# A change to a kernel

A Trainium2 kernel in Tile. Each change is traced through the code before it is run; then its result is given, and at the end why.

## The inputs

From the reference program:

~~~python
D_MODEL = 1024
BATCH = 1
SEQ = 1024
DEPTH = 1
CHUNK = 64
GMLP_BLOCK = 128
GMLP_GROUPS = 4
GMLP_WIDTH = D_MODEL
GMLP_GROUP_DIM = GMLP_WIDTH // GMLP_GROUPS
SB_HEADS = 16
SB_HEAD_DIM = 64
SB_WIDTH = SB_HEADS * SB_HEAD_DIM
SB_QBLOCK = 128
D_FF = 2816
N_BRANCHES = 2
D_IN = 2 * GMLP_WIDTH + 3 * SB_WIDTH + N_BRANCHES * D_MODEL
EPS = 1e-6
kernel_name = "hybrid_gmlp_stickbreaking_macaron_block"
_drawn_inputs = setup_inputs
def setup_inputs(seed: int = 0) -> dict:
    key = jax.random.key(seed)
    ks = jax.random.split(key, 24)
    f32 = jnp.float32
    def nrm(k, shape, fan_in):
        return jax.random.normal(k, shape, f32) * (fan_in ** -0.5)
    def gain(k, shape):
        return 1.0 + 0.05 * jax.random.normal(k, shape, f32)
    L = DEPTH
    return {
        "x": jax.random.normal(ks[0], (BATCH, SEQ, D_MODEL), f32),
        "ff1_norm": gain(ks[1], (L, D_MODEL)),
        "ff1_w_gate": nrm(ks[2], (L, D_MODEL, D_FF), D_MODEL),
        "ff1_w_up": nrm(ks[3], (L, D_MODEL, D_FF), D_MODEL),
        "ff1_w_down": nrm(ks[4], (L, D_FF, D_MODEL), D_FF),
        "mix_norm": gain(ks[5], (L, D_MODEL)),
        "w_in": nrm(ks[6], (L, D_MODEL, D_IN), D_MODEL),
        "b_gate": 0.05 * jax.random.normal(ks[7], (L, N_BRANCHES * D_MODEL), f32),
        "gmlp_ln_g": gain(ks[8], (L, GMLP_GROUPS, GMLP_GROUP_DIM)),
        "gmlp_ln_b": 0.05 * jax.random.normal(ks[9], (L, GMLP_GROUPS, GMLP_GROUP_DIM), f32),
        "gmlp_w_s": nrm(ks[10], (L, GMLP_GROUPS, GMLP_BLOCK, GMLP_BLOCK), GMLP_BLOCK),
        "gmlp_b_s": 1.0 + 0.1 * jax.random.normal(ks[11], (L, GMLP_GROUPS, GMLP_BLOCK), f32),
        "w_branch_a": nrm(ks[12], (L, GMLP_WIDTH, D_MODEL), GMLP_WIDTH),
        "w_branch_b": nrm(ks[13], (L, SB_WIDTH, D_MODEL), SB_WIDTH),
        "w_out": nrm(ks[14], (L, D_MODEL, D_MODEL), D_MODEL),
        "ff2_norm": gain(ks[15], (L, D_MODEL)),
        "ff2_w_gate": nrm(ks[16], (L, D_MODEL, D_FF), D_MODEL),
        "ff2_w_up": nrm(ks[17], (L, D_MODEL, D_FF), D_MODEL),
        "ff2_w_down": nrm(ks[18], (L, D_FF, D_MODEL), D_FF),
        "final_norm": gain(ks[19], (D_MODEL,)),
    }
def setup_inputs(seed=0):
    import zlib
    import numpy as np
    out = dict(_drawn_inputs(seed))
    spreads = {}
    factors = {'b_gate': 5.74, 'gmlp_ln_g': 4.546, 'gmlp_ln_b': 4.081, 'ff2_norm': 3.284}
    for name, (base, spread) in spreads.items():
        noise = np.random.default_rng([zlib.crc32(name.encode()), seed]).standard_normal(out[name].shape)
        drawn = base * np.exp(spread * noise) if base else spread * noise
        out[name] = __import__('jax').numpy.asarray(drawn.astype(out[name].dtype))
    for name, factor in factors.items():
        out[name] = (out[name] * factor).astype(out[name].dtype)
    return out
~~~

## The kernel

This version passes the check below. Parts that the changes do not touch are left out, as marked.

~~~python
from contextlib import ExitStack
import concourse.bass as bass
import concourse.tile as tile
from concourse import mybir
from concourse.masks import make_identity
F32 = mybir.dt.float32
F32R = mybir.dt.float32r
AF = mybir.ActivationFunctionType
ALU = mybir.AluOpType
PSUM = bass.MemoryType.PSUM
P = 128
S = 1024
D = 1024
DFF = 2816
NK = D // P
NT = S // P
HALF = 512
NHEAD = 16
HD = 64
EPS = 1e-6
XNF, XNB = 7, 5
GAT = 4
KPB, BTB, WTB, DVB = 3, 6, 3, 4
FCH = 2
C_U, C_V, C_Q, C_K, C_VV, C_GA, C_GB = 0, 1024, 2048, 3072, 4096, 5120, 6144
class Kernel:
    def __init__(self, ctx, tc, a, out):
        self.tc, self.nc, self.a, self.out, self.ctx = tc, tc.nc, a, out, ctx
        pool = lambda name, bufs, **k: ctx.enter_context(tc.tile_pool(name=name, bufs=bufs, **k))
        self.dram = pool("dram", 1, space=bass.MemoryType.DRAM)
        self.const = pool("const", 1)
        self.hp = pool("hp", 4)
        self.wp = pool("wp", 1, reuse_waits="tile")
    def mixer_psum(self, tag, name):
        bufs = {"p0": 3, "p1": 2, "p2": 2, "p3": 1}[tag]
        return self.ps.tile([P, HALF], F32, tag=tag, bufs=bufs, name=name)
    def load_w(self, src, a, b, early=False):
        nc = self.nc
        raw = self.wp.tile([P, 1024], F32, tag="raw", bufs=2, name="raw")
        nc.sync.dma_start(out=raw.rearrange("p (a b) -> p a b", a=a), in_=src)
        hi, lo = (self.wp.tile([P, 1024], F32R, tag="wf", bufs=6, name="wf") for _ in range(2))
        nc.scalar.copy(hi, raw)
        (nc.gpsimd if early else nc.vector).tensor_tensor(lo, raw, hi.bitcast(F32), op=ALU.subtract)
        return hi.rearrange("p (a b) -> p a b", a=a), lo.rearrange("p (a b) -> p a b", a=a)
    def load_cols(self, w, c0, kt0=0, nk=NK, n=P, early=False):
        src = w[kt0 * P:(kt0 + nk) * P, c0:c0 + n].rearrange("(k p) c -> p k c", p=P)
        return self.load_w(src, nk, n, early)
    def mm3(self, ps, lh, ll, rh, rl, first, last):
        mm = self.nc.tensor.matmul
        mm(ps, lhsT=lh, rhs=rh, start=first, stop=False)
        mm(ps, lhsT=lh, rhs=rl, start=False, stop=False)
        mm(ps, lhsT=ll, rhs=rh, start=False, stop=last)
    def split(self, hi, lo, src):
        self.nc.scalar.copy(hi, src)
        self.nc.vector.tensor_tensor(lo, src, hi.bitcast(F32), op=ALU.subtract)
    def proj_t(self, tag, wh, wl, half, rhs=None):
        ps = self.psum(tag, "pj")
        for k in range(NK):
            rh, rl = rhs(k, half) if rhs else (self.h[half][part][:, k, :] for part in range(2))
            self.mm3(ps, wh[:, k, :], wl[:, k, :], rh, rl, k == 0, k == NK - 1)
        return ps
    def proj_halves(self, *ws):
        ps = [self.psum("p0", "pj") for _ in ws]
        for q in range(2):
            qs = slice(q * 256, q * 256 + 256)
            for o, (wh, wl) in zip(ps, ws):
                for k in range(NK):
                    self.mm3(o[:, qs], wh[:, k, :], wl[:, k, :], *(self.h[0][part][:, k, qs] for part in range(2)), k == 0, k == NK - 1)
        return ps
    def utile(self, name, dt=F32, shape=(P, HALF)):
        return self.up.tile(list(shape), dt, tag="u", name=name)
    def gtile(self, name, dt=F32):
        return self.gp.tile([P, HALF], dt, tag="v", bufs=8, name=name)
    def rstd(self, x2, sq):
        nc = self.nc
        ss = self.np_.tile([P, 2], F32, tag="ss", bufs=2, name="ss")
        for i in range(2):
            nc.scalar.activation(sq, x2[i], AF.Square, accum_out=ss[:, i:i + 1])
        r = self.np_.tile([P, 2], F32, tag="rs", bufs=2, name="rs")
        nc.vector.tensor_scalar(r[:, 0:1], ss[:, 0:1], ss[:, 1:2], 1.0 / D, op0=ALU.add, op1=ALU.mult)
        nc.vector.tensor_scalar(r[:, 0:1], r[:, 0:1], EPS, None, op0=ALU.add)
        nc.gpsimd.tensor_tensor(r[:, 1:2], r[:, 0:1], self.neghalf, op=ALU.pow)
        return r[:, 1:2]
    def normed(self, x, gain, tiles, offload, sq=None):
        nc = self.nc
        far = [i for i in range(2) if i >= 2 - offload]
        for i in far:
            nc.gpsimd.tensor_tensor(tiles[i], x[i], gain[i], op=ALU.mult)
        r = self.rstd(x, sq if offload == 2 else tiles[0])
        for i in range(2):
            if i in far:
                nc.scalar.activation(tiles[i], tiles[i], AF.Copy, scale=r)
            else:
                nc.vector.scalar_tensor_tensor(tiles[i], x[i], r, gain[i], op0=ALU.mult, op1=ALU.mult)
    def gain(self, g):
        t = [self.utile("gain") for _ in range(2)]
        for i in range(2):
            self.nc.sync.dma_start(out=t[i], in_=g[i * HALF:(i + 1) * HALF].partition_broadcast(P))
        return t
    def new_h(self):
        return [[self.hp.tile([P, NK, HALF], F32R, tag="h", name=f"h{half}{part}") for part in range(2)] for half in range(2)]
    def norm_t(self, x, t, gain, h):
        half, c = t // 4, (t % 4) * P
        xns = [self.np_.tile([P, HALF], F32, tag="xn", bufs=XNF, name="xn") for _ in range(2)]
        self.normed(x, gain, xns, 1)
        def finish():
            for i, ps in enumerate(self.transposed(xns)):
                o = [h[half][part][:, i * 4:i * 4 + 4, c:c + P] for part in range(2)]
                self.split(o[0], o[1], ps.rearrange("p (k c) -> p k c", k=4))
        return finish
    def form(self, pool, tag, bufs, src, sub=None):
        f = pool.tile([P, 2, HALF], F32R, tag=tag, bufs=bufs, name=tag)
        self.nc.scalar.copy(f[:, 0, :], src)
        (sub or self.nc.vector.tensor_tensor)(f[:, 1, :], src, f[:, 0, :].bitcast(F32), op=ALU.subtract)
        return f
    def sums(self, tile, a11, a12, a21, a22):
        tt = self.nc.vector.tensor_tensor
        s1, s2, s3, s4 = (tile() for _ in range(4))
        tt(s1, a21, a22, op=ALU.add)
        tt(s2, s1, a11, op=ALU.subtract)
        tt(s3, a11, a21, op=ALU.subtract)
        tt(s4, a12, s2, op=ALU.subtract)
        return s1, s2, s3, s4
    def mm3f(self, ps, lh, ll, rh, rl, first, last):
        mm = self.nc.tensor.matmul
        mm(ps, lhsT=lh, rhs=rh, start=first, stop=False, skip_group_check=True)
        mm(ps, lhsT=lh, rhs=rl, start=False, stop=False, skip_group_check=True)
        mm(ps, lhsT=ll, rhs=rh, start=False, stop=last, skip_group_check=True)
    def transposed(self, xn):
        ps = []
        for i in range(2):
            p = self.psum("p2", "nt")
            for k in range(4):
                self.nc.tensor.transpose(p[:, k * P:(k + 1) * P], xn[i][:, k * P:(k + 1) * P], self.ident)
            ps.append(p)
        return ps
    def put(self, form, t, src, sub):
        c = (t % 4) * P
        hi, lo = form[:, :, 0, c:c + P], form[:, :, 1, c:c + P]
        r3 = src.rearrange("p (k c) -> p k c", k=4)
        self.nc.scalar.copy(hi, r3)
        sub(lo, r3, hi.bitcast(F32), op=ALU.subtract)
    def first_forms(self):
        return {n: self.hp.tile([P, 4, 2, HALF], F32R, tag="h", name=n) for n in ("B11", "B21", "T1", "T2")}
    def held(self, T, name, t):
        return T[name][:, :, 0, (t % 4) * P:(t % 4 + 1) * P].bitcast(F32)
    def lo_forms(self, t, xn, T):
        for name, hold, n in zip(("B11", "B21"), ("T1", "T2"), self.transposed(xn)):
            self.put(T[name], t, n, self.nc.vector.tensor_tensor)
            c = (t % 4) * P
            hi, lo = (T[name][:, :, part, c:c + P].bitcast(F32) for part in range(2))
            self.nc.gpsimd.tensor_tensor(self.held(T, hold, t).bitcast(F32R), hi, lo, op=ALU.add)
    def hi_forms(self, t, xn, T, tmp):
        tt, pt = self.nc.vector.tensor_tensor, self.nc.gpsimd.tensor_tensor
        n = self.transposed(xn)
        b11, b21 = self.held(T, "T1", t), self.held(T, "T2", t)
        r3 = lambda y: y.rearrange("p (k c) -> p k c", k=4)
        t1, t2, t3, t4 = (tmp("t", 4) for _ in range(4))
        tt(r3(t1), r3(n[0]), b11, op=ALU.subtract)
        tt(t2, n[1], t1, op=ALU.subtract)
        self.put(T["B22"], t, n[1], tt)
        tt(r3(t3), r3(t2), b11, op=ALU.subtract)
        self.put(T["T1"], t, t1, tt)
        tt(r3(t4), r3(t2), b21, op=ALU.subtract)
        self.put(T["T2"], t, t2, tt)
        self.put(T["T4"], t, t4, pt)
        self.put(T["T3"], t, t3, tt)
    def ffn(self, xsrc, gain_src, wg, wu, wd, before, after, T=None):
        nc, tc, tt = self.nc, self.tc, self.nc.vector.tensor_tensor
        nff, nj, nhead = DFF // P, DFF // P // 2, 4
        ready = T is not None
        scratch = {n: self.dram.tile([nj * P, D], F32, name=f"{self.stage}_{n}") for n in ("a11a12", "s2s1", "s3s4", "a22t4", "t2t1", "t3")}
        def dst(n, j, i=None):
            cs = slice(0, D) if i is None else slice(i * HALF, (i + 1) * HALF)
            return scratch[n][j * P:(j + 1) * P, cs]
        cut = lambda y: [y[:, i * HALF:(i + 1) * HALF] for i in range(2)]
        with ExitStack() as outer:
            fps = outer.enter_context(tc.tile_pool(name="fps", bufs=8, space=PSUM, reuse_waits="tile"))
            self.psum = lambda tag, name: fps.tile([P, HALF], F32, tag="ps", name=name)
            bp = outer.enter_context(tc.tile_pool(name="bp", bufs=1, reuse_waits="tile"))
            count = {"raw": 0, "wf": 0}
            def rawt():
                count["raw"] += 1
                own = count["raw"] % 2 == 0
                return (bp if own else self.wp).tile([P, D], F32, tag="raw", bufs=2, name="raw")
            def wform(src, sub=None):
                count["wf"] += 1
                own = count["wf"] % 4 == 0
                return self.form(bp if own else self.wp, "wf", 2 if own else 6, src, sub)
            with tc.tile_pool(name="tp", bufs=3, reuse_waits="tile") as tp, tc.tile_pool(name="pg", bufs=1, reuse_waits="tile") as pg:
                T = T or self.first_forms()
                T.update({n: tp.tile([P, 4, 2, HALF], F32R, tag="h", name=n) for n in ("T3", "T4", "B22")})
                def weights(w, f):
                    r = rawt()
                    nc.sync.dma_start(out=r.rearrange("p (k c) -> p k c", k=NK), in_=w[:, f * P:(f + 1) * P].rearrange("(k p) c -> p k c", p=P))
                    return cut(r)
                def passes(ps, f, right, first, last=True, cs=slice(0, HALF)):
                    for k in range(4):
                        ks = slice(k * P, (k + 1) * P)
                        self.mm3f(ps[:, cs], f[:, 0, ks], f[:, 1, ks], T[right][:, k, 0, cs], T[right][:, k, 1, cs], first and k == 0, last and k == 3)
                def product(ps, src, right, first, last=True):
                    passes(ps, wform(src), right, first, last)
                def head(f, sub=None):
                    gate = weights(wg, f)
                    return [gate, [wform(g, sub) for g in gate], self.psum("ps", "pb"), None]
                def head_part(h, cs=slice(0, HALF)):
                    first = cs.start == 0
                    h[3] = h[3] or self.psum("ps", "pa")
                    passes(h[2], h[1][0], "B11", first, True, cs)
                    passes(h[3], h[1][1], "B21", first, True, cs)
                def head_end(h):
                    gate, _, b, a = h
                    glo = pg.tile([P, HALF], F32, tag="glo", bufs=4, name="glo")
                    nc.scalar.copy(glo, b)
                    tt(glo, a, glo, op=ALU.add)
                    return gate, b, glo
                with tc.tile_pool(name="pre", bufs=1, reuse_waits="tile") as pre, tc.manual_schedule(engines={mybir.EngineType.PE, mybir.EngineType.SP}):
                    tmp = lambda tag, bufs: pre.tile([P, HALF], F32, tag=tag, bufs=bufs, name=tag)
                    self.np_ = pre
                    gain = pre.tile([P, D], F32, tag="gain", name="gain")
                    x, heads = {}, {}
                    def load(t):
                        x[t] = pre.tile([P, D], F32, tag="xr", bufs=3, name="xr")
                        nc.sync.dma_start(out=x[t], in_=xsrc[t * P:(t + 1) * P, :])
                    def norm(t):
                        xn = [tmp("xn", 4) for _ in range(2)]
                        self.normed(cut(x[t]), cut(gain), xn, 1 if t < 4 else 2, tmp("sq", 1) if t >= 4 else None)
                        return xn
                    pool = nc.gpsimd.tensor_tensor
                    q = [slice(i * 256, (i + 1) * 256) for i in range(2)]
                    full = lambda f: heads.update({f: head_end(heads[f])})
                    if ready:
                        heads[0], heads[1] = head(0, pool), head(1, pool)
                        nc.sync.dma_start(out=gain, in_=gain_src.partition_broadcast(P))
                        for t in (4, 5, 6):
                            load(t)
                        work = {4: 0, 5: 1, 6: 2, 7: 3}
                    else:
                        load(0)
                        nc.sync.dma_start(out=gain, in_=gain_src.partition_broadcast(P))
                        load(1), load(2)
                        heads[0] = head(0, pool)
                        load(3)
                        heads[1] = head(1, pool)
                        self.lo_forms(0, norm(0), T)
                        self.lo_forms(1, norm(1), T)
                        head_part(heads[0], q[0])
                        load(4)
                        self.lo_forms(2, norm(2), T)
                        head_part(heads[1], q[0])
                        load(5)
                        self.lo_forms(3, norm(3), T)
                        load(6)
                        for f in range(2):
                            head_part(heads[f], q[1])
                            full(f)
                        work = {5: 2, 6: 3}
                    for t in range(4, NT):
                        xn = norm(t)
                        if t in work:
                            f = work[t]
                            if f not in heads:
                                heads[f] = head(f, pool)
                            head_part(heads[f])
                            full(f)
                        if t == 4:
                            load(7)
                        self.hi_forms(t, xn, T, tmp)
                with tc.tile_pool(name="pa", bufs=1, reuse_waits="tile") as pa:
                    tile = lambda tag, bufs: pa.tile([P, HALF], F32, tag=tag, bufs=bufs, name=tag)
                    def gated(g, u):
                        s = tile("gs", 2)
                        nc.scalar.activation(s, g, AF.Sigmoid)
                        nc.vector.scalar_tensor_tensor(s, g, 0.5, s, op0=ALU.mult, op1=ALU.mult)
                        tt(u, u, s, op=ALU.mult)
                        return u
                    def tail(f, gate, b, glo):
                        a11, a12 = weights(wg, f) if f < nhead else gate
                        a21, a22 = weights(wu, f)
                        s1, s2, s3, s4 = self.sums(lambda: tile("ws", 3), a11, a12, a21, a22)
                        product(b, s2, "T2", False)
                        w = tile("pe", 3)
                        nc.scalar.copy(w, b)
                        d = self.psum("ps", "pd")
                        product(d, s1, "T1", True)
                        product(b, s3, "T3", False)
                        v = tile("pe", 3)
                        nc.scalar.copy(v, b)
                        e = self.psum("ps", "pe")
                        product(e, a22, "T4", True)
                        uhi, ulo = tile("act", 5), tile("act", 5)
                        tt(uhi, d, v, op=ALU.add)
                        product(d, s4, "B22", False)
                        tt(ulo, v, e, op=ALU.subtract)
                        lo = gated(glo, ulo)
                        tt(w, d, w, op=ALU.add)
                        return lo, gated(w, uhi)
                    def pairs():
                        return [pa.tile([P, D], F32, tag="as", bufs=3, name="as") for _ in range(2)]
                    def left_sums(j, a11, a12, a21, a22):
                        s21, s34 = pairs()
                        self.sums(iter((s21[:, HALF:], s21[:, :HALF], s34[:, :HALF], s34[:, HALF:])).__next__, a11, a12, a21, a22)
                        for n, i, y in (("a11a12", 0, a11), ("a11a12", 1, a12), ("a22t4", 0, a22), ("s2s1", None, s21), ("s3s4", None, s34)):
                            nc.sync.dma_start(out=dst(n, j, i), in_=y)
                    def right_sums(j):
                        r = [rawt() for _ in range(2)]
                        for i in range(2):
                            nc.sync.dma_start(out=r[i], in_=wd[(2 * j + i) * P:(2 * j + i + 1) * P, :])
                        (b11, b12), (b21, b22) = cut(r[0]), cut(r[1])
                        t21, t34 = pairs()
                        (t2, t1), (t3, t4) = cut(t21), cut(t34)
                        tt(t1, b12, b11, op=ALU.subtract)
                        tt(t2, b22, t1, op=ALU.subtract)
                        tt(t3, b22, b12, op=ALU.subtract)
                        tt(t4, t2, b21, op=ALU.subtract)
                        for n, i, y in (("t2t1", None, t21), ("t3", 0, t3), ("a22t4", 1, t4)):
                            nc.sync.dma_start(out=dst(n, j, i), in_=y)
                    for f in range(nff):
                        if f not in heads:
                            heads[f] = head(f)
                            head_part(heads[f])
# ... lines 322 to 328 left out
            with tc.tile_pool(name="pb", bufs=1, reuse_waits="tile") as pb:
                self.np_ = pb
                x = [pb.tile([P, D], F32, tag="x", bufs=NT, name="x") for _ in range(NT)]
                xh = lambda t, i: x[t][:, i * HALF:(i + 1) * HALF]
                def pair(src):
                    r = rawt() if len(src) == 1 else pb.tile([P, D], F32, tag="rw", bufs=3, name="rw")
                    for i, y in enumerate(src):
                        o = r if len(src) == 1 else r[:, i * HALF:(i + 1) * HALF]
                        nc.sync.dma_start(out=o if len(y.shape) == 2 else o.rearrange("p (r c) -> p r c", r=2), in_=y)
                    return cut(r)
                def pform(j, src):
                    return wform(src) if j % 2 == 0 else self.form(pb, "pf", 8, src)
                def step(fl, fr, bank, t, first, last):
                    ts = slice(t * P, (t + 1) * P)
                    self.mm3f(bank, fl[:, 0, ts], fl[:, 1, ts], fr[:, 0, :], fr[:, 1, :], first, last)
                banks = lambda: [self.psum("ps", "pd") for _ in range(4)]
                def two(left, right, A, B, fresh):
                    for j in range(nj):
                        (la, lb), (ra, rb) = pair(left(j)), pair(right(j))
                        fs = [pform(j, y) for y in (la, ra, lb, rb)]
                        for t in range(4):
                            step(fs[0], fs[1], A[t], t, j == 0 and "A" in fresh, j == nj - 1)
                            step(fs[2], fs[3], B[t], t, j == 0 and "B" in fresh, j == nj - 1)
                A, B = banks(), banks()
# ... lines 353 to 359 left out
                B = banks()
# ... lines 361 to 366 left out
                gain = pb.tile([P, D], F32, tag="gain", name="gain")
# ... lines 368 to 371 left out
                def late(n, src):
                    return self.form(pb, "pf", 8, src) if n < 8 else self.form(bp, "wf", 2, src)
                def last(js, ts, load=True):
                    for j in js:
                        if load:
                            fs[j] = [late((j - 6) * 2 + i, y) if j >= 6 else wform(y) for i, y in enumerate(pair([dst("a22t4", j)]))]
                        for t in ts:
                            step(*fs[j], A[t], t, j == 0, j == nj - 1)
# ... lines 380 to 397 left out
    def piece(self, x, act, wds, t, i, tags):
        c = (t % 4) * P
        ps = self.psum(tags[t % 2], "pd")
        for k in range(FCH):
            ah, al = act[k]
            self.mm3(ps, ah[:, c:c + P], al[:, c:c + P], wds[i][0][:, k, :], wds[i][1][:, k, :], k == 0, k == FCH - 1)
        self.nc.vector.tensor_tensor(x[t][i], ps, x[t][i], op=ALU.add)
    def attention(self, ap, ydram):
        nc, w_in = self.nc, self.a["w_in"][0]
        def proj_v(quad):
            units = [self.load_cols(w_in, C_VV + quad * 256, kt0, 4, 256) for kt0 in (0, 4)]
            vt = []
            for t in range(NT):
# ... lines 411 to 419 left out
                v = pool.tile([P, 4, 2, HD], F32R, tag="v", bufs=8, name="v")
# ... lines 421 to 423 left out
        def proj_qk(pair):
            lo, hi = slice(0, HD), slice(HD, P)
            kl = [ap.tile([P, S], F32R, tag="kl", bufs=3, name="kl") for _ in range(2)]
            q = [ap.tile([P, S], F32R, tag="q", bufs=3, name="q") for _ in range(2)]
            kh = [ap.tile([P, S], F32R, tag="kh", bufs=3, name="kh") for _ in range(2)]
# ... lines 429 to 443 left out
        def head(hd, q, kh, kl, vt):
            hq, e = hd % 4, hd % 2
            own = slice(e * HD, e * HD + HD)
            other = slice(HD - e * HD, P - e * HD)
            for c in range(4):
                if c % 2 == 0:
                    av = self.psum("p3", "av")
                wts = []
                for b in (2 * c, 2 * c + 1):
                    kend = (b + 1) * P
                    kp = ap.tile([P, S], F32, tag="kp", bufs=KPB, name="kp")
                    bts = []
                    for s0 in range(0, kend, HALF):
                        n = min(HALF, kend - s0)
                        z = self.psum("p0", "z")
                        nc.tensor.matmul(z[:, :n], lhsT=q[:, b * P:(b + 1) * P], rhs=kh[:, s0:s0 + n], start=True, stop=False)
                        nc.tensor.matmul(z[:, :n], lhsT=q[:, b * P:(b + 1) * P], rhs=kl[:, s0:s0 + n], start=False, stop=True)
                        bt = ap.tile([P, HALF], F32, tag="bt", bufs=BTB, name="bt")
                        nc.scalar.activation(kp[:, s0:s0 + n], z[:, :n], AF.Sigmoid, scale=-(HD ** -0.5))
                        nc.scalar.activation(bt[:, :n], z[:, :n], AF.Sigmoid, scale=HD ** -0.5)
                        bts.append(bt)
                    dk = kp[:, b * P:kend]
                    db = bts[-1][:, (b % 4) * P:(b % 4 + 1) * P]
                    for d, fill in ((dk, 1.0), (db, 0.0)):
                        nc.gpsimd.affine_select(d, d, pattern=[[-1, P]], compare_op=ALU.is_gt, fill=fill, base=0, channel_multiplier=1)
                    rev = kp[:, 0:kend][:, ::-1]
                    nc.vector.tensor_tensor_scan(rev, rev, rev, 1.0, op0=ALU.mult, op1=ALU.bypass)
                    for i, bt in enumerate(bts):
                        n = min(HALF, kend - 1 - i * HALF)
                        eng = nc.vector if i == 1 and b >= DVB else nc.gpsimd
                        eng.tensor_tensor(bt[:, :n], bt[:, :n], kp[:, i * HALF + 1:i * HALF + 1 + n], op=ALU.mult)
                    wts.append(bts)
                ac = (c % 2) * 256
                for j0 in range(0, 2 * c + 2, 2):
                    diag = j0 == 2 * c
                    n = 384 if diag else 512
                    tr = self.psum("p2", "tr")
                    for jj in range(2):
                        j = j0 + jj
                        for bb in range(2):
                            if diag and jj == 1 and bb == 0:
                                continue
                            o = jj * 256 + bb * P - (P if diag and jj == 1 else 0)
                            nc.tensor.transpose(tr[:, o:o + P], wts[bb][j // 4][:, (j % 4) * P:(j % 4 + 1) * P], self.ident)
                    wt = ap.tile([P, 2, HALF], F32R, tag="wt", bufs=WTB, name="wt")
                    self.split(wt[:, 0, :n], wt[:, 1, :n], tr[:, :n])
                    for jj in range(2):
                        lhs = vt[j0 + jj][:, hq].rearrange("p t d -> p (t d)")
                        o0 = P if diag and jj == 1 else 0
                        for part in range(2):
                            nc.tensor.matmul(
                                av[:, ac + o0:ac + 256], lhsT=lhs, rhs=wt[:, part, jj * 256:jj * 256 + 256 - o0],
                                start=j0 + jj + part == 0, stop=diag and jj == 1 and part == 1,
                            )
                if c % 2 == 1:
                    cs = slice((c // 2) * HALF, (c // 2 + 1) * HALF)
                    y = ap.tile([P, HALF], F32, tag="y", bufs=1, name="y")
                    nc.scalar.copy(y[own, :], av[other, :])
                    nc.vector.tensor_tensor(y[own, :], av[own, :], y[own, :], op=ALU.add)
                    nc.sync.dma_start(out=ydram[hd * HD:(hd + 1) * HD, cs], in_=y[own, :])
# ... lines 504 to 514 left out
    def gmlp(self, bs):
        nc, a, w_in = self.nc, self.a, self.a["w_in"][0]
        def uv_part(g):
# ... lines 518 to 522 left out
            for b in range(NT):
# ... lines 524 to 531 left out
                vg = self.np_.tile([P, 256], F32, tag="xn", bufs=XNB, name="vg")
                nc.scalar.activation(vg, ps[:, :256], AF.Gelu)
                st = self.np_.tile([P, 6], F32, tag="st", bufs=2, name="st")
                nc.vector.bn_stats(st, vg)
                mv = self.np_.tile([P, 4], F32, tag="mv", bufs=2, name="mv")
# ... lines 537 to 547 left out
        def u_part(g, i, ut):
            wh, wl = self.load_cols(w_in, C_U + g * 256 + i * P)
            for half in range(2):
                ps = self.proj_t("p0", wh, wl, half)
                ut[i, half] = self.utile("ut")
                nc.scalar.activation(ut[i, half], ps, AF.Gelu)
        def mixing(g):
            raw = self.np_.tile([P, P], F32, tag="xn", bufs=XNB, name="wsraw")
            nc.sync.dma_start(out=raw, in_=a["gmlp_w_s"][0, g])
            ps = self.psum("p2", "wst")
            nc.tensor.transpose(ps[:, :P], raw, self.ident)
            wt = self.utile("wm", F32R, (P, 2, P))
            self.split(wt[:, 0, :], wt[:, 1, :], ps[:, :P])
            nc.vector.memset(wt[64:P, :, 0:64].bitcast(F32), 0.0)
            return wt
        pa = {}
        for g in range(4):
            wm = mixing(g)
            vl, ut = uv_part(g)
            ya = {}
            for half in range(2):
                for i in range(2):
                    ps = self.psum("p2", "sm")
                    for b in range(4):
                        vh, vlo = (vl[half * 4 + b][:, part, i * P:(i + 1) * P] for part in range(2))
                        self.mm3(ps[:, b * P:(b + 1) * P], vh, vlo, wm[:, 0, :], wm[:, 1, :], True, True)
                    pv = ps.rearrange("p (b t) -> p b t", b=4)
                    nc.vector.tensor_tensor(pv, pv, bs[:, g:g + 1, :].broadcast_to([P, 4, P]), op=ALU.add)
                    nc.vector.tensor_tensor(ps, ps, ut[i, half], op=ALU.mult)
                    ya[i, half] = self.utile("yah", F32R), self.utile("yal", F32R)
                    self.split(*ya[i, half], ps)
            for c in range(2):
                wh, wl = self.load_cols(a["w_branch_a"][0], c * HALF, 2 * g, 2, HALF)
                for d in range(4 * c, 4 * c + 4):
                    ds = slice((d - 4 * c) * P, (d - 4 * c + 1) * P)
                    for half in range(2):
                        ps = self.psum("p0", "pa")
                        for i in range(2):
                            self.mm3(ps, wh[:, i, ds], wl[:, i, ds], *ya[i, half], i == 0, i == 1)
                        if g == 0:
                            pa[d, half] = self.utile("pa")
                            nc.vector.tensor_copy(pa[d, half], ps)
                        else:
                            nc.vector.tensor_tensor(pa[d, half], ps, pa[d, half], op=ALU.add)
        return pa
    def run(self):
        nc, tc, a, ctx = self.nc, self.tc, self.a, self.ctx
        self.ident = self.const.tile([P, P], F32, name="ident")
        make_identity(nc, self.ident)
        self.neghalf = self.const.tile([P, 1], F32, name="neghalf")
        nc.vector.memset(self.neghalf, -0.5)
        bgate = self.const.tile([P, 16], F32, name="bgate")
        xmid = self.dram.tile([S, D], F32, name="xmid")
        xres = self.dram.tile([S, D], F32, name="xres")
        ydram = self.dram.tile([D, S], F32, name="ydram")
        w_in = a["w_in"][0]
        self.stage = "f1"
        hm = self.new_h()
        def after(t, x, gain):
            for i in range(2):
                nc.sync.dma_start(out=xmid[t * P:(t + 1) * P, i * HALF:(i + 1) * HALF], in_=x[i])
            return self.norm_t(x, t, gain, hm)
        self.ffn(a["x"][0], a["ff1_norm"][0], a["ff1_w_gate"][0], a["ff1_w_up"][0], a["ff1_w_down"][0], a["mix_norm"][0], after)
        self.h = hm
        with ExitStack() as mixer:
            pool = lambda name, bufs, **k: mixer.enter_context(tc.tile_pool(name=name, bufs=bufs, reuse_waits="tile", **k))
            self.gp, self.ps = pool("gp", 8), pool("ps", 2, space=PSUM)
            self.psum = self.mixer_psum
            T = self.mixer(xmid, xres, ydram, bgate)
        self.stage = "f2"
        def after3(t, x, gain):
            xo = [self.np_.tile([P, HALF], F32, tag="xn", bufs=XNF, name="xo") for _ in range(2)]
            self.normed(x, gain, xo, 1)
            for i in range(2):
                nc.sync.dma_start(out=self.out[0, t * P:(t + 1) * P, i * HALF:(i + 1) * HALF], in_=xo[i])
        self.ffn(xres, a["ff2_norm"][0], a["ff2_w_gate"][0], a["ff2_w_up"][0], a["ff2_w_down"][0], a["final_norm"], after3, T)
    def mixer(self, xmid, xres, ydram, bgate):
        nc, tc, a = self.nc, self.tc, self.a
        w_in = a["w_in"][0]
        nc.sync.dma_start(out=bgate, in_=a["b_gate"][0].rearrange("(c p) -> p c", p=P))
        with tc.tile_pool(name="attn", bufs=2, reuse_waits="tile") as ap:
            self.attention(ap, ydram)
        with tc.tile_pool(name="u2", bufs=42, reuse_waits="tile") as self.up, tc.tile_pool(name="np2", bufs=3, reuse_waits="tile") as self.np_:
            def gate(col, row, d, tag="p0", early=False):
                gh, gl = self.load_cols(w_in, col + d * P)
                out = []
                for half in range(2):
                    ps = self.proj_t(tag, gh, gl, half)
                    out.append(self.gtile("gate") if early else self.utile("gate"))
                    nc.scalar.activation(out[half], ps, AF.Sigmoid, bias=bgate[:, row + d:row + d + 1])
                return out
            ga = {d: gate(C_GA, 0, d, "p1", True) for d in range(GAT)}
            bs = self.utile("bs", F32, (P, 4, P))
            nc.sync.dma_start(out=bs.rearrange("p g t -> p (g t)"), in_=a["gmlp_b_s"][0].rearrange("g t -> (g t)").partition_broadcast(P))
            ma = self.gmlp(bs)
            for d in range(NK):
                g = ga.pop(d) if d in ga else gate(C_GA, 0, d, "p1", True)
                for half in range(2):
                    nc.vector.tensor_tensor(ma[d, half], ma[d, half], g[half], op=ALU.mult)
            gb = {}
            yb = [[], None]
            def load_y(k, half, hi, lo):
                raw = self.np_.tile([P, HALF], F32, tag="xn", bufs=XNB, name="yraw")
                nc.sync.dma_start(out=raw, in_=ydram[k * P:(k + 1) * P, half * HALF:(half + 1) * HALF])
                self.split(hi, lo, raw)
            for d in range(NK):
                gb[d, 0], gb[d, 1] = gate(C_GB, NK, d, "p0", d < NK // 2)
                yb[0].append((self.utile("ybh", F32R), self.utile("ybl", F32R)))
                load_y(d, 0, *yb[0][d])
            yb[1] = [self.hp.tile([P, NK, HALF], F32R, tag="h", name=f"yb{part}") for part in range(2)]
            for k in range(NK):
                load_y(k, 1, *(yb[1][part][:, k, :] for part in range(2)))
            yrhs = lambda k, half: yb[0][k] if half == 0 else (yb[1][part][:, k, :] for part in range(2))
            m = {}
            for d in range(NK):
                wh, wl = self.load_cols(a["w_branch_b"][0], d * P)
                for half in range(2):
                    ps = self.proj_t("p0", wh, wl, half, yrhs)
                    nc.vector.tensor_tensor(ps, ps, gb[d, half], op=ALU.mult)
                    nc.vector.tensor_tensor(ps, ps, ma[d, half], op=ALU.add)
                    mh, ml = self.utile("mh", F32R), (self.gtile if d < NK // 2 else self.utile)("ml", F32R)
                    self.split(mh, ml, ps)
                    m[d, half] = mh, ml
            x = [[None, None] for _ in range(NT)]
            for t in range(NT):
                for i in range(2):
                    x[t][i] = self.utile("x")
                    nc.sync.dma_start(out=x[t][i], in_=xmid[t * P:(t + 1) * P, i * HALF:(i + 1) * HALF])
            gain = self.gain(a["ff2_norm"][0])
            T = self.first_forms()
            xn = {}
            def after2(t):
                for i in range(2):
                    nc.sync.dma_start(out=xres[t * P:(t + 1) * P, i * HALF:(i + 1) * HALF], in_=x[t][i])
                if t < 4:
                    xn[t] = [self.utile("xn") for _ in range(2)]
                    self.normed(x[t], gain, xn[t], 1)
            with tc.manual_schedule(engines={mybir.EngineType.PE}):
                for half in range(2):
                    for c0 in range(0, NK, FCH):
                        wds = [self.load_cols(a["w_out"][0], i * HALF, c0, FCH, HALF) for i in range(2)]
                        ts = range(4 * half, 4 * half + 4)
                        act = [m[c0 + k, half] for k in range(FCH)]
                        if c0 + FCH < NK:
                            for i in range(2):
                                for n, t in enumerate(ts):
                                    self.piece(x, act, wds, t, i, ("p0", "p1"))
                                    if half == 1 and c0 == 0 and n % 2:
                                        self.lo_forms(2 * i + n // 2, xn[2 * i + n // 2], T)
                        else:
                            for t in ts:
                                for i in range(2):
# ... lines 700 to 702 left out
_INS = [
# ... lines 704 to 707 left out
def kernel(**inputs):
    import numpy as np
    import concourse.bacc as bacc
    from concourse.bass_utils import run_bass_kernel_spmd
    nc = bacc.Bacc("TRN2", target_bir_lowering=False, num_devices=1)
    arrays, args = {}, {}
    for name in _INS:
        v = np.ascontiguousarray(inputs[name])
        arrays[f"in_{name}_dram"] = v
        args[name] = nc.dram_tensor(f"in_{name}_dram", v.shape, mybir.dt.from_np(v.dtype), kind="ExternalInput").ap()
    out = nc.dram_tensor("out_dram", (1, S, D), F32, kind="ExternalOutput").ap()
    with tile.TileContext(nc, schedule_with_timeline_sim=True) as tc, ExitStack() as ctx:
        Kernel(ctx, tc, args, out).run()
    r = run_bass_kernel_spmd(nc, [arrays], core_ids=[0])
    return r.results[0]["out_dram"]
~~~

## The check

Each version is built for the chip and then run in the instruction-level simulator with its race detector on. The run must end, and the outputs must be finite and agree with the reference within bounds. A version can fail by a data race, a semaphore race, a deadlock, NaN or inf, wrong values, a read of memory that it has not written, or a refusal by the build. The simulator fills memory that was never written with NaN and refuses most reads of bytes that still belong to an earlier tile. Tile gives a tile its slot at its first write; tiles of one tag take their slots in the order in which the code first writes them, while other ready work may be reordered; a deadlock over slots is found when the kernel is built.

## Change 1, to the kernel above

~~~diff
--- before.py
+++ after.py
@@ -81,17 +81,12 @@
         nc.vector.tensor_scalar(r[:, 0:1], r[:, 0:1], EPS, None, op0=ALU.add)
         nc.gpsimd.tensor_tensor(r[:, 1:2], r[:, 0:1], self.neghalf, op=ALU.pow)
         return r[:, 1:2]
-    def normed(self, x, gain, tiles, offload, sq=None):
+    def normed(self, x, gain, tiles):
         nc = self.nc
-        far = [i for i in range(2) if i >= 2 - offload]
-        for i in far:
-            nc.gpsimd.tensor_tensor(tiles[i], x[i], gain[i], op=ALU.mult)
-        r = self.rstd(x, sq if offload == 2 else tiles[0])
-        for i in range(2):
-            if i in far:
-                nc.scalar.activation(tiles[i], tiles[i], AF.Copy, scale=r)
-            else:
-                nc.vector.scalar_tensor_tensor(tiles[i], x[i], r, gain[i], op0=ALU.mult, op1=ALU.mult)
+        nc.gpsimd.tensor_tensor(tiles[1], x[1], gain[1], op=ALU.mult)
+        r = self.rstd(x, tiles[0])
+        nc.vector.scalar_tensor_tensor(tiles[0], x[0], r, gain[0], op0=ALU.mult, op1=ALU.mult)
+        nc.scalar.activation(tiles[1], tiles[1], AF.Copy, scale=r)
     def gain(self, g):
         t = [self.utile("gain") for _ in range(2)]
         for i in range(2):
@@ -102,7 +97,7 @@
     def norm_t(self, x, t, gain, h):
         half, c = t // 4, (t % 4) * P
         xns = [self.np_.tile([P, HALF], F32, tag="xn", bufs=XNF, name="xn") for _ in range(2)]
-        self.normed(x, gain, xns, 1)
+        self.normed(x, gain, xns)
         def finish():
             for i, ps in enumerate(self.transposed(xns)):
                 o = [h[half][part][:, i * 4:i * 4 + 4, c:c + P] for part in range(2)]
@@ -128,10 +123,10 @@
         mm(ps, lhsT=ll, rhs=rh, start=False, stop=last, skip_group_check=True)
     def transposed(self, xn):
         ps = []
-        for i in range(2):
+        for x in xn:
             p = self.psum("p2", "nt")
             for k in range(4):
-                self.nc.tensor.transpose(p[:, k * P:(k + 1) * P], xn[i][:, k * P:(k + 1) * P], self.ident)
+                self.nc.tensor.matmul(p[:, k * P:(k + 1) * P], lhsT=x[:, k * P:(k + 1) * P], rhs=self.ident, is_transpose=True, start=k == 0, stop=True, skip_group_check=True)
             ps.append(p)
         return ps
     def put(self, form, t, src, sub):
@@ -141,30 +136,31 @@
         self.nc.scalar.copy(hi, r3)
         sub(lo, r3, hi.bitcast(F32), op=ALU.subtract)
     def first_forms(self):
-        return {n: self.hp.tile([P, 4, 2, HALF], F32R, tag="h", name=n) for n in ("B11", "B21", "T1", "T2")}
-    def held(self, T, name, t):
-        return T[name][:, :, 0, (t % 4) * P:(t % 4 + 1) * P].bitcast(F32)
+        return {n: self.hp.tile([P, 4, 2, HALF], F32R, tag="h", name=n) for n in ("B11", "B21")}
     def lo_forms(self, t, xn, T):
-        for name, hold, n in zip(("B11", "B21"), ("T1", "T2"), self.transposed(xn)):
+        for name, n in zip(("B11", "B21"), self.transposed(xn)):
             self.put(T[name], t, n, self.nc.vector.tensor_tensor)
-            c = (t % 4) * P
-            hi, lo = (T[name][:, :, part, c:c + P].bitcast(F32) for part in range(2))
-            self.nc.gpsimd.tensor_tensor(self.held(T, hold, t).bitcast(F32R), hi, lo, op=ALU.add)
+    def plus(self, ps, sign, form, t):
+        c = (t % 4) * P
+        for part in range(2):
+            self.nc.tensor.matmul(ps, lhsT=self.unit[sign], rhs=form[:, :, part, c:c + P], start=False, stop=True, skip_group_check=True)
     def hi_forms(self, t, xn, T, tmp):
-        tt, pt = self.nc.vector.tensor_tensor, self.nc.gpsimd.tensor_tensor
-        n = self.transposed(xn)
-        b11, b21 = self.held(T, "T1", t), self.held(T, "T2", t)
-        r3 = lambda y: y.rearrange("p (k c) -> p k c", k=4)
-        t1, t2, t3, t4 = (tmp("t", 4) for _ in range(4))
-        tt(r3(t1), r3(n[0]), b11, op=ALU.subtract)
-        tt(t2, n[1], t1, op=ALU.subtract)
-        self.put(T["B22"], t, n[1], tt)
-        tt(r3(t3), r3(t2), b11, op=ALU.subtract)
-        self.put(T["T1"], t, t1, tt)
-        tt(r3(t4), r3(t2), b21, op=ALU.subtract)
-        self.put(T["T2"], t, t2, tt)
-        self.put(T["T4"], t, t4, pt)
-        self.put(T["T3"], t, t3, tt)
+        tt = self.nc.vector.tensor_tensor
+        diff = tmp("diff", 2)
+        self.nc.gpsimd.tensor_tensor(diff, xn[1], xn[0], op=ALU.subtract)
+        b12, b22 = self.transposed(xn)
+        d = self.transposed([diff])[0]
+        self.put(T["B22"], t, b22, tt)
+        self.put(T["T3"], t, d, tt)
+        def second():
+            self.plus(b12, -1, T["B11"], t)
+            self.put(T["T1"], t, b12, tt)
+            self.plus(d, 1, T["B11"], t)
+            self.put(T["T2"], t, d, tt)
+        def third():
+            self.plus(d, -1, T["B21"], t)
+            self.put(T["T4"], t, d, tt)
+        return second, third
     def ffn(self, xsrc, gain_src, wg, wu, wd, before, after, T=None):
         nc, tc, tt = self.nc, self.tc, self.nc.vector.tensor_tensor
         nff, nj, nhead = DFF // P, DFF // P // 2, 4
@@ -189,7 +185,8 @@
                 return self.form(bp if own else self.wp, "wf", 2 if own else 6, src, sub)
             with tc.tile_pool(name="tp", bufs=3, reuse_waits="tile") as tp, tc.tile_pool(name="pg", bufs=1, reuse_waits="tile") as pg:
                 T = T or self.first_forms()
-                T.update({n: tp.tile([P, 4, 2, HALF], F32R, tag="h", name=n) for n in ("T3", "T4", "B22")})
+                for i, n in enumerate(("T2", "T1", "T3", "T4", "B22")):
+                    T[n] = (self.hp if i < 2 else tp).tile([P, 4, 2, HALF], F32R, tag="h", name=n)
                 def weights(w, f):
                     r = rawt()
                     nc.sync.dma_start(out=r.rearrange("p (k c) -> p k c", k=NK), in_=w[:, f * P:(f + 1) * P].rearrange("(k p) c -> p k c", p=P))
@@ -202,12 +199,13 @@
                     passes(ps, wform(src), right, first, last)
                 def head(f, sub=None):
                     gate = weights(wg, f)
-                    return [gate, [wform(g, sub) for g in gate], self.psum("ps", "pb"), None]
-                def head_part(h, cs=slice(0, HALF)):
+                    return [gate, [wform(g, sub) for g in gate], None, None]
+                def head_part(h, cs=slice(0, HALF), which=(2, 3)):
                     first = cs.start == 0
-                    h[3] = h[3] or self.psum("ps", "pa")
-                    passes(h[2], h[1][0], "B11", first, True, cs)
-                    passes(h[3], h[1][1], "B21", first, True, cs)
+                    for n, right in ((2, "B11"), (3, "B21")):
+                        if n in which:
+                            h[n] = h[n] or self.psum("ps", "pba"[n - 2:n])
+                            passes(h[n], h[1][n - 2], right, first, True, cs)
                 def head_end(h):
                     gate, _, b, a = h
                     glo = pg.tile([P, HALF], F32, tag="glo", bufs=4, name="glo")
@@ -224,7 +222,7 @@
                         nc.sync.dma_start(out=x[t], in_=xsrc[t * P:(t + 1) * P, :])
                     def norm(t):
                         xn = [tmp("xn", 4) for _ in range(2)]
-                        self.normed(cut(x[t]), cut(gain), xn, 1 if t < 4 else 2, tmp("sq", 1) if t >= 4 else None)
+                        self.normed(cut(x[t]), cut(gain), xn)
                         return xn
                     pool = nc.gpsimd.tensor_tensor
                     q = [slice(i * 256, (i + 1) * 256) for i in range(2)]
@@ -254,18 +252,26 @@
                         for f in range(2):
                             head_part(heads[f], q[1])
                             full(f)
-                        work = {5: 2, 6: 3}
+                        work = {4: 2, 5: 3}
                     for t in range(4, NT):
+                        f = work.get(t)
+                        if f is not None and f not in heads:
+                            heads[f] = head(f, pool)
                         xn = norm(t)
-                        if t in work:
-                            f = work[t]
-                            if f not in heads:
-                                heads[f] = head(f, pool)
-                            head_part(heads[f])
-                            full(f)
+                        if ready:
+                            head_part(heads[f], which=(2,))
+                        second, third = self.hi_forms(t, xn, T, tmp)
                         if t == 4:
                             load(7)
-                        self.hi_forms(t, xn, T, tmp)
+                        if f is not None:
+                            head_part(heads[f], which=(3,) if ready else (2,))
+                            if ready:
+                                full(f)
+                        second()
+                        if f is not None and not ready:
+                            head_part(heads[f], which=(3,))
+                            full(f)
+                        third()
                 with tc.tile_pool(name="pa", bufs=1, reuse_waits="tile") as pa:
                     tile = lambda tag, bufs: pa.tile([P, HALF], F32, tag=tag, bufs=bufs, name=tag)
                     def gated(g, u):
@@ -594,6 +600,9 @@
         nc, tc, a, ctx = self.nc, self.tc, self.a, self.ctx
         self.ident = self.const.tile([P, P], F32, name="ident")
         make_identity(nc, self.ident)
+        self.unit = {sign: self.const.tile([P, P], F32R, name=name) for sign, name in ((1, "plus"), (-1, "minus"))}
+        for sign, u in self.unit.items():
+            nc.vector.tensor_scalar(u, self.ident, float(sign), None, op0=ALU.mult)
         self.neghalf = self.const.tile([P, 1], F32, name="neghalf")
         nc.vector.memset(self.neghalf, -0.5)
         bgate = self.const.tile([P, 16], F32, name="bgate")
@@ -617,7 +626,7 @@
         self.stage = "f2"
         def after3(t, x, gain):
             xo = [self.np_.tile([P, HALF], F32, tag="xn", bufs=XNF, name="xo") for _ in range(2)]
-            self.normed(x, gain, xo, 1)
+            self.normed(x, gain, xo)
             for i in range(2):
                 nc.sync.dma_start(out=self.out[0, t * P:(t + 1) * P, i * HALF:(i + 1) * HALF], in_=xo[i])
         self.ffn(xres, a["ff2_norm"][0], a["ff2_w_gate"][0], a["ff2_w_up"][0], a["ff2_w_down"][0], a["final_norm"], after3, T)
@@ -681,7 +690,7 @@
                     nc.sync.dma_start(out=xres[t * P:(t + 1) * P, i * HALF:(i + 1) * HALF], in_=x[t][i])
                 if t < 4:
                     xn[t] = [self.utile("xn") for _ in range(2)]
-                    self.normed(x[t], gain, xn[t], 1)
+                    self.normed(x[t], gain, xn[t])
             with tc.manual_schedule(engines={mybir.EngineType.PE}):
                 for half in range(2):
                     for c0 in range(0, NK, FCH):
~~~

### Trace

1. Hunks in order.
- `normed`: loses `offload` and `sq`; it always takes half 1 by GpSimd and ScalarE and half 0 by VectorE.
- `norm_t`, `norm`, `after3`, `after2`: call it with three arguments.
- `transposed`: four `matmul(..., is_transpose=True, start=k == 0)` into one bank.
- `first_forms`: only B11 and B21. `held` is gone, and `lo_forms` no longer fills T1/T2.
- `plus`: new, a matmul by ±identity with `start=False`.
- `hi_forms`: three PSUM tiles, a `diff` tag of 2, and returned closures `second`, `third`. The tags `t` (4) and `sq` (1) vanish.
- `ffn`: T2 and T1 are now created here, still from `hp`; `head` takes no PSUM tile; `head_part` has `which`; `work` and the t loop are reordered.
- `run`: F32R constants `plus`, `minus`.

2. `normed`. Does a dropped argument leave a caller behind? The four printed calls all use the new form. GpSimd writes `tiles[1] = x[1]*gain[1]`. `rstd` writes its squares into `tiles[0]`, and VectorE then overwrites `tiles[0]` from `x[0]`, `r`, `gain[0]`. ScalarE scales `tiles[1]` in place. This is the old `offload=1` path line for line, and `sq` had no reader other than the old case 2.

3. `transposed`, written bits. The Trainium skill's PSUM page says a start matmul clears the bits of the whole 2 KiB bank in the quadrants it writes, and a matmul without it overwrites where the bit is clear. At k=0 all four quadrants are cleared and columns 0..127 written; k=1 finds 128..255 clear and overwrites, and so on up to k=3 at 384..511. At the end all 512 columns carry data and set bits, since that page records that an fp32 transpose sets them. Starting every k would have left only the last 128 columns set.

4. Could k=1 run ahead of k=0 in `finish`? Each `xns[i]` is last written by a single instruction, so the input of all four transposes becomes ready at once. The tile gets its slot at the first write, which is k=0, and TensorE matmuls complete in program order. Nothing printed makes a later k ready earlier.

5. Operands. `lhsT=x[:, ...]` is F32 [128,128], `rhs=self.ident` is F32 and the output F32, matching `out = in.T @ identity`. `plus` uses `self.unit[sign]`, F32R [128,128], with `form[:, :, part, c:c+P]`, F32R [128,4,128], 512 moving columns into one 512-column bank. The rhs has two free dims and `ps` one; the element counts agree and the bank limit is met. The output is 2-D while the input is 3-D, and nothing printed shows how strictly the builder compares them. Constants ±1 are exact in F32R, and `nc.vector.tensor_scalar(u, self.ident, float(sign), ...)` writes them after `make_identity`.

6. Algebra, t=4, c=0. Old: T1=b12-b11, T2=b22-T1, T3=T2-b11, T4=T2-b21. Hence T3=b22-b12. New: `diff = xn[1]-xn[0]`, so d=b22-b12=T3. `plus(b12,-1,B11)` gives b12-b11=T1. `plus(d,1,B11)` gives b22-b12+b11=T2. `plus(d,-1,B21)` gives T2-b21=T4. Both parts, hi and lo, are added, so precision stays near fp32. Columns are `(t % 4) * P`, pairing token block 4 with block 0, and block 7 with 3. All signs agree.

7. Does an accumulation overwrite a value still being read? `put(T["T3"], t, d, tt)` reads d on ScalarE and VectorE; then `plus(d, 1, ...)` writes the same tile. The accesses are traced in that order, so the framework orders the write after both reads, and again before T2 and T4. The same holds between `plus(b12,...)` and `put(T1)`.

8. PSUM slots, 8 of tag `ps`, with PE in written order. First ffn: heads 0 and 1 leave b0, b1 after `full`. t=4: b12, b22, d make 5, b2 makes 6, a2 makes 7. t=5: b0..b2 plus 3 plus b3 plus a3 is 8. t=6 and t=7: b0..b3 plus 3 is 7. Second ffn: t=4 takes b0, three, a0, or 5; t=7 takes b0..b3, three, a3, or 8. If an earlier d is not yet free, its final reader follows PE work already issued, so no cycle arises.

9. `head_part` halves. `q[1].start` is 256, so `first` is False and columns 256..511 meet bits cleared by `q[0]`. With `which=(3,)` and the default slice, `first` is True on a new bank. `"pba"[0:2]` and `[1:3]` are only names. In the second ffn, `heads[f]` at t=6 exists before `head_part`, because `head(f, pool)` moved ahead of `norm(t)`. The final f loop calls `head` then `head_part`; lines 322 to 328 are left out and not guessed at.

10. SP order. First ffn at t=4: the weight DMA of head 2, then `load(7)`, which needs the slot of x[4], released by `norm(4)`. The third raw tile is `wp`'s second slot, so it waits for nothing. wf tiles through head 3: counts 1,2,3,5,6,7 in `wp` (6 slots), 4 and 8 in `bp` (2 slots). `xn` needs 2 per t of 4 slots and `diff` 1 of 2; their readers are PE transposes already ahead.

11. `hp`, 4 slots. First ffn: B11, B21, T1, T2, with `hm` first written only in `after`. Mixer: the two yb tiles plus B11, B21 make 4, fewer demands than before. T1 and T2 of the second ffn take the yb slots, whose readers finished in `w_branch_b`. T1 is written before T2 although T2 is created first; slots follow the write. Are T1, T2 fully written before use? t=4..7 cover four column blocks, both parts.

12. Space, bytes per partition, limit about 212992. const: 512+512+512+32+64=1632. Distinct names act as distinct tags. Mixer: hp 65536, wp 32768, gp 16384, u2 86016, np2 xn 10240 plus st, mv, ss, rs 256, in all 211200; with const 212832. It fits, thinly, and gmlp is partly left out. `pb`: 65536+32768+16384 plus x 32768, rw 12288, pf 32768, gain 4096, xn 14336, ss/rs 128 is 211072, with const 212704. `pre` shrinks by 6144.

13. Engines. GpSimd touches only `xn`, `diff` and weight forms in SBUF. T4's subtract moved to VectorE, which its new PSUM source requires, and each such instruction has one PSUM input.

14. Weighing. The riskiest new access is the `start=False` accumulation of `plus` onto transposed data; it is closed by `start=k == 0`, which leaves every column's bit set. Remaining doubts are the thin margin in space and the 3-D moving operand against a 2-D output. The forecast is that the version passes.

Verdict before the run: it passes the check (chance of passing: 82 in 100).

### Result

The version passed the check. It also gave the right result on a Trainium2 chip.

## Why change 1 passed

A near version deadlocked:

~~~text
DeadlockException: Deadlock detected!
Tile unit_72 (needed by I-74, InstTensorScalarPtr from kernel.py::605) is waiting for a slot of tag 'unit' (without tag= or offset=, a tile's tag is its name) of pool 'const' (bufs=1); all of that tag's slots are held by unit_71.
Tile raw_737 (needed by I-738, InstDMACopy from kernel.py::192) is waiting for a slot of tag 'raw' (without tag= or offset=, a tile's tag is its name) of pool 'wp' (bufs=2); all of that tag's slots are held by raw_618, raw_724.
[cut]
~~~

From that version to this one:

~~~diff
--- before.py
+++ after.py
@@ -127,5 +127,5 @@
             p = self.psum("p2", "nt")
             for k in range(4):
-                self.nc.tensor.transpose(p[:, k * P:(k + 1) * P], x[:, k * P:(k + 1) * P], self.ident)
+                self.nc.tensor.matmul(p[:, k * P:(k + 1) * P], lhsT=x[:, k * P:(k + 1) * P], rhs=self.ident, is_transpose=True, start=k == 0, stop=True, skip_group_check=True)
             ps.append(p)
         return ps
@@ -601,5 +601,5 @@
         self.ident = self.const.tile([P, P], F32, name="ident")
         make_identity(nc, self.ident)
-        self.unit = {sign: self.const.tile([P, P], F32R, name="unit") for sign in (1, -1)}
+        self.unit = {sign: self.const.tile([P, P], F32R, name=name) for sign, name in ((1, "plus"), (-1, "minus"))}
         for sign, u in self.unit.items():
             nc.vector.tensor_scalar(u, self.ident, float(sign), None, op0=ALU.mult)
~~~

The place that could most easily break is the pair of new constants in pool `const`, opened by `pool("const", 1)`. Without `tag=`, the message says, a tile's tag is its name, and the code gives that pool one slot per tag. Both tiles stay live: `plus` reads `self.unit[sign]` with sign 1 and -1 until the last `hi_forms` of the second ffn.

The near version named both tiles `unit`. Its message says `unit_72`, needed by I-74, an `InstTensorScalarPtr`, waits for the slot of tag `unit` held by `unit_71`. That is the second pass of the loop that writes `u` from `self.ident`. `unit_71` cannot be released before its later readers. Those include matmuls of `hi_forms`, which alternate between both signs in written order on TensorE, so the wait is never met. The report on `raw_737` is likely a consequence of the stalled work; the message does not link them.

The line that removes this deadlock is `for sign, name in ((1, "plus"), (-1, "minus"))`: two names, two tags, one slot each, 512 bytes apiece. The deciding rule comes from the message. The failed build gives no program, so nothing reached a chip; the passing version ran right there.

The trace in hindsight. The forecast was right. Step 12 decided it with "Distinct names act as distinct tags"; it used this for the space sum and did not follow what one shared name would do. Its totals recount: 212832 and 212704 bytes of about 208 KiB, a thin margin.

Step 13 is false: "GpSimd touches only `xn`, `diff` and weight forms in SBUF". It also reads `x` and `gain`, writes `r[:, 1:2]` with `pow`, and works on `kp` and `bt` in `attention`, all in SBUF. Step 10 is incomplete where it says of `xn` and `diff` that "their readers are PE transposes": GpSimd also reads both halves of `xn` to form `diff`.

Step 12's mixer total rests on a partly left-out `gmlp`, and step 9 leaves lines 322 to 328 open. The pass settles the doubt of step 5 on the 3-D moving operand against a 2-D output, and the fit in space.

To carry over. When a change creates several long-lived tiles in a comprehension inside a one-buffer pool in SBUF, check that each has its own name or tag, or that the tiles pass a `bufs=` that covers them all, because an untagged tile's tag is its name and, without such a `bufs=`, tiles that share it share the single slot.
